# A change to a kernel

A Trainium2 kernel in raw Bass. Each change is traced through the code before it is run; then its result is given, and at the end why.

## The inputs

From the reference program:

~~~python
D_MODEL = 1024
BATCH = 1
SEQ = 256
DEPTH = 1
HEAD_DIM = 64
MIX_WIDTH = D_MODEL
ATT_HEADS = 8
GDN_HEADS = 8
ATT_WIDTH = ATT_HEADS * HEAD_DIM
GDN_WIDTH = GDN_HEADS * HEAD_DIM
MOBA_BLOCK = 256
MOBA_TOPK = 3
MOBA_QCHUNK = 32
GDN_CHUNK = 64
CONV_WIDTH = 4
D_FF = 4 * D_MODEL
REL_BUCKETS = 32
REL_MAX_EXACT = 16
REL_MAX_DIST = 128
EPS = 1e-6
IN_SIZES = [ATT_WIDTH, ATT_WIDTH, ATT_WIDTH, 3 * GDN_WIDTH, GDN_WIDTH, GDN_HEADS, GDN_HEADS]
IN_COLS = sum(IN_SIZES)
CONV_WIDTH_2 = D_MODEL
CONV_K = 3
RET_HEADS = 4
RET_QK_DIM = D_MODEL // RET_HEADS
RET_V_DIM = 2 * RET_QK_DIM
RET_QK = RET_HEADS * RET_QK_DIM
RET_V = RET_HEADS * RET_V_DIM
CHUNK = 128
ROPE_BASE = 10000.0
D_FF_2 = -(-8 * D_MODEL // (3 * 256)) * 256
IN_SIZES_2 = (CONV_WIDTH_2, CONV_WIDTH_2, CONV_WIDTH_2, RET_QK, RET_QK, RET_V, RET_V, D_MODEL, D_MODEL)
N_IN = sum(IN_SIZES_2)
_drawn_inputs = setup_inputs
def setup_inputs(seed=0):
    out = dict(first_inputs(seed))
    for name, value in second_inputs(seed + 1).items():
        if name != "x":
            out[name + "_2"] = value
    return out
def setup_inputs(seed=0):
    import zlib
    import numpy as np
    out = dict(_drawn_inputs(seed))
    spreads = {}
    factors = {'g_ret_2': 6.306, 'g_ffn_2': 3.732}
    for name, (base, spread) in spreads.items():
        noise = np.random.default_rng([zlib.crc32(name.encode()), seed]).standard_normal(out[name].shape)
        drawn = base * np.exp(spread * noise) if base else spread * noise
        out[name] = __import__('jax').numpy.asarray(drawn.astype(out[name].dtype))
    for name, factor in factors.items():
        out[name] = (out[name] * factor).astype(out[name].dtype)
    return out
~~~

## The kernel

This version passes the check below. Parts that the changes do not touch are left out, as marked.

~~~python
import math
from contextlib import ExitStack
import numpy as np
import concourse.bass as bass
from concourse import mybir
F32 = mybir.dt.float32
FR = mybir.dt.float32r
ALU = mybir.AluOpType
ACT = mybir.ActivationFunctionType
AXX = mybir.AxisListType.X
EPS = 1e-6
S = 256
# ... lines 13 to 18 left out
def buckets():
    d = np.arange(256)
    large = 16 + (np.log(np.maximum(d, 1).astype(np.float32) / np.float32(16))
# ... lines 22 to 28 stand in the diff
    i = np.arange(128)[:, None]
    j = np.arange(128)[None, :]
    low = (i // (2 * s) == j // (2 * s)) & (i // s % 2 == 1) & (j // s % 2 == 0)
    return (low | (i == j)).astype(np.float32)
def table_gdn():
    i = np.arange(128)[:, None]
    j = np.arange(128)[None, :]
    same = i // BASE == j // BASE
    parts = [(i <= j).astype(np.float32), -(i < j).astype(np.float32), np.ones((128, 128), np.float32),
# ... lines 38 to 65 left out
    b = np.maximum(m - n, 0).astype(np.float32).reshape(128, 512)
    return np.ascontiguousarray(np.concatenate([a, b], 1))
# ... lines 68 to 74 stand in the diff
    for i in range(2, 16):
        u += [("B", "w_up", 256 * i), ("A", "w_down", 2 * (i - 2))]
    u += [("A", "w_down", 28), ("A", "w_down", 30)]
    u += [("C", "w_in_2", 5120, k) for k in (0, 4)]
    for i in range(4):
        u += [("B", "w_in_2", 256 * i), ("B", "w_in_2", 2048 + 256 * i), ("B", "w_in_2", 1024 + 256 * i)]
    for i in range(4):
        u += [("B", "w_in_2", 3072 + 256 * i), ("B", "w_in_2", 4096 + 256 * i)]
# ... lines 83 to 111 left out
class Line:
    def __init__(self, sem):
        self.sem, self.at, self.strict = sem, {}, False
    def begin(self, e):
        self.e, self.n, self.met, self.arrivals = e, 0, {}, {}
    def tick(self, *names):
        self.n += 1
        for name in names:
            self.at[name] = self.n
        return 1
    def mark(self, name):
        self.at[name] = self.n
    def wait_ge(self, by, name):
        value = by.at[name] if self.strict else by.at.get(name, 1)
        if value and self.met.get(by, 0) < value:
            self.met[by] = value
            self.e.wait_ge(by.sem, value)
    def wait_dma(self, sem, value=16):
        if self.arrivals.get(sem, 0) < value:
            self.arrivals[sem] = value
            self.e.wait_ge(sem, value)
# ... lines 133 to 137 left out
def bc(a, n):
    return a.unsqueeze(2).broadcast_to([128, a.shape[1], n])
def rep(a, m):
    return a.unsqueeze(1).broadcast_to([128, m, a.shape[1]])
def cols(c):
    return slice(c * 512, c * 512 + 512)
def heads(a):
    return a.rearrange("p (h n) -> p h n", n=64)
def halves(a):
    return a.rearrange("p (a s) -> p a s", a=2)
# ... lines 148 to 159 left out
def memory(nc, top):
    M = Memory()
    def sb(stack, name, shape, dt=F32):
        return stack.enter_context(nc.sbuf_tensor("t_" + name, shape, dt))
    M.banks = top.enter_context(nc.psum_tensor("banks", [128, 8, 512], F32))
    M.bank = [M.banks[:, i, :] for i in range(8)]
    M.raw = sb(top, "raw", [128, RR, U])
    M.wh = sb(top, "wh", [128, HR, U], FR)
    M.wl = sb(top, "wl", [128, HR, U], FR)
    M.hx = sb(top, "hx", [128, 8, 2, S], FR)
    M.hh, M.hl = M.hx[:, :, 0, :], M.hx[:, :, 1, :]
    M.x = sb(top, "x", [128, 2, D])
    M.xt = sb(top, "xt", [128, 2, D])
    M.ident = sb(top, "ident", [128, 128])
    M.small = sb(top, "small", [128, 256])
    st = M.st = sb(top, "st", [128, 128])
    M.half = sb(top, "half", [128, 128])
    hold = sb(top, "hold", [128, 2048])
    M.wbc = hold[:, 0:1024]
    M.rest = M.wbc.rearrange("p (i n) -> p i n", i=2)
    M.junk, M.junk2 = hold[:, 1024:1536], hold[:, 1536:2048]
    M.ms, M.mp, M.part, M.xpart = st[:, 0:2], st[:, 2:4], st[:, 4:8], st[:, 8:12]
    M.lg, M.sp = st[:, 16:24], st[:, 24:32]
    M.mv, M.rs = st[:, 40:44].rearrange("p (n w) -> p n w", w=2), st[:, 44:46]
    with ExitStack() as p1:
        cin = M.cin = sb(p1, "cin", [128, 12, S + 3])
        cout = M.cout = sb(p1, "cout", [128, 12, S])
        tm = M.tm = sb(p1, "tm", [128, 2, 1536])
        kb = M.kb = sb(p1, "kb", [128, 2, 512])
        M.dU = sb(p1, "dU", [128, 16, 128])
        M.AT = hold[:].rearrange("p (s n) -> p s n", n=128)
        tab = M.tab = sb(p1, "tab", [128, 10, 128])
        gs = M.gs = sb(p1, "gs", [128, 256])
        M.rbc = sb(p1, "rbc", [128, S])[:]
        cin1 = cin[:].rearrange("p a b -> p (a b)")
        cout1 = cout[:].rearrange("p a s -> p (a s)")
        M.ng8 = kb[:, 0, 0:384]
        M.xT = cout1[:, 0:8 * S]
        M.X = cin1[:, 0:1024].rearrange("p (s n) -> p s n", s=16)
        M.sq = cin1[:, 0:2048]
        M.zz = cin1[:, 2048:3072].rearrange("p (t n) -> p t n", t=2)
        M.nearby = M.xt[:].rearrange("p t (s n) -> p (t s) n", n=128)
        M.XT = M.xt[:, 0, :].rearrange("p (s n) -> p s n", n=64)
        fold = tab[:, 7:10, :].rearrange("p a n -> p (a n)")
        M.levels = [fold[:, 64 * l:64 * l + 64] for l in range(len(LEVELS))]
        M.same64, M.eye64 = fold[:, 192:256], fold[:, 256:320]
# ... lines 206 to 212 stand in the diff
        M.sa1, M.eb1, M.sn = gs[:, 0:16], gs[:, 16:32], gs[:, 32:48]
        M.ea, M.beta, M.graw, M.gcum = gs[:, 48:56], gs[:, 56:72], gs[:, 72:88], gs[:, 88:104]
        M.fold = gs[:, 208:224]
        M.eg, M.kdx, M.rn, M.so = gs[:, 104:120], gs[:, 120:136], gs[:, 136:168], gs[:, 176:192]
        M.ab_ = M.ng8[:, 0:128].rearrange("p (s i) -> p s i", i=BASE)
        M.xc = M.ng8[:, 128:256].rearrange("p (s i) -> p s i", i=BASE)
        M.pr = M.ng8[:, 256:384].rearrange("p (s i) -> p s i", i=BASE)
        M.co = M.sq[:, 1024:2048]
        M.Ug = [heads(kb[:, g, :]) for g in range(2)]
        M.zt = cout1[:, 0:1024].rearrange("p (c n) -> p c n", c=2)
        M.vn, M.S1 = tm[:, 1, 0:512], tm[:, 1, 512:768]
        M.o_all = M.sq[:, 0:1024].rearrange("p (c n) -> p c n", c=2)
        M.qs, M.r1 = M.sq[:, 1024:1536], M.sq[:, 1536:2048]
        M.osq = kb[:].rearrange("p c n -> p (c n)")
        with ExitStack() as pa:
            M.qT = sb(pa, "qT", [128, 4, S])
            M.kTa = sb(pa, "kTa", [128, 4, S])
            M.va = sb(pa, "va", [128, 2, 512])
            M.P = sb(pa, "P", [128, 2, 384])
# ... lines 232 to 240 left out
        M.up = sb(p2, "up", [128, 2, 512])
        M.tail = sb(p2, "tail", [128, 2, 512])
        M.rl = sb(p2, "rl", [128, 2, 512])
        M.sqb = sb(p2, "sqb", [128, 2, 512])
        M.mh = sb(p2, "mh", [128, 6, S], FR)
        M.ml = sb(p2, "ml", [128, 6, S], FR)
    with ExitStack() as p3:
        M.ya = sb(p3, "ya", [128, 2, D])
        M.Dm = sb(p3, "Dm", [128, 4, 512])
        M.vv = sb(p3, "vv", [128, 2, 512])
# ... lines 251 to 261 left out
        M.gt = sb(p3, "gt", [128, 4, S])
        M.rt = sb(p3, "rt", [128, 2, 512])
        M.ry = sb(p3, "ry", [128, 4, S])
        M.rh = sb(p3, "rh", [128, 4, S], FR)
        M.rlo = sb(p3, "rlo", [128, 4, S], FR)
        M.sg = sb(p3, "sg", [128, 2, 2, 512])
        M.gh = sb(p3, "gh", [128, 8, S], FR)
        M.gl_ = sb(p3, "gl_", [128, 8, S], FR)
        M.bn = sb(p3, "bn", [128, 2, 8])
    with ExitStack() as p4:
        M.gl = sb(p4, "gl", [128, 2, 512])
        M.gsum = sb(p4, "gsum", [128, 2, 512])
        M.usum = sb(p4, "usum", [128, 2, 512])
        M.gtail = sb(p4, "gtail", [128, 2, 512])
        M.utail = sb(p4, "utail", [128, 2, 512])
        M.fh = sb(p4, "fh", [128, 4, S], FR)
        M.fl = sb(p4, "fl", [128, 4, S], FR)
    return M
def build(nc, A, out):
    with ExitStack() as top:
        M = memory(nc, top)
        PE, AC, DV, PO = (Line(top.enter_context(nc.semaphore(n + "_done"))) for n in ("pe", "act", "dve", "pool"))
        raw_in = [top.enter_context(nc.semaphore(f"raw_in{i}")) for i in range(RR)]
        LD = {n: top.enter_context(nc.semaphore("in_" + n)) for n in (
            "x0", "x1", "small", "ident", "tab", "onehot", "neg", "rbT", "scr", "skew", "post_mix", "post_mlp",
            "dist", "rope", "g_final", "pre", "wab", *(f"T{h}" for h in range(8)), *(f"xT{p}" for p in range(4)),
            *(f"W{i}_{p}" for i, n in PIECES.items() for p in range(n - 1)))}
        s_out = top.enter_context(nc.semaphore("out_written"))
        at = {}
        H, W = (M.hh, M.hl), (M.wh, M.wl)
        bank, st, gs, tab, ident = M.bank, M.st, M.gs, M.tab, M.ident
# ... lines 293 to 297 left out
        def tensor(e):
# ... lines 299 to 301 left out
            def take(tile, b=None):
                if b is None:
                    b = 4 + turn[0] % 4
                    turn[0] += 1
                at[tile] = b
                return b
# ... lines 308 to 310 left out
            def drain(b, by, name):
                free[b] = (by, name)
            def next_unit():
                i = unit[0]
                unit[0] += 1
                return i
            def all_of(by, name):
                return lambda k: q.wait_ge(by, name)
# ... lines 319 to 326 stand in the diff
                opened(b)
                order = [(c, k, n) for c in range(2) for k in range(8) for n in range(3)]
                for n_, (c, k, n) in enumerate(order):
                    w, a = ((0, 0), (0, 1), (1, 0))[n]
                    m = e.matmul(bank[b][:, c * S:c * S + S], W[w][:, h, k * 256 + c * 128:k * 256 + c * 128 + 128],
                                 H[a][:, k, :], start=k == 0 and n == 0, stop=k == 7 and n == 2)
                    if mid and n_ == 23:
                        mid()
                m.then_inc(q.sem, q.tick(tile, ("unit", i)))
                drain(b, by, name)
            def pieced_unit(tile, by, name, mid=None):
                b, i = take(tile), next_unit()
                assert PLAN[i][0] == "B" and i in PIECES, (i, PLAN[i], tile)
# ... lines 340 to 352 left out
                drain(b, by, name)
            def wide_unit(tile, arrived, by, name, mid=None, pair=None):
# ... lines 355 to 359 left out
                assert PLAN[i][0] == "B" and b % 2 == 0, (i, PLAN[i], tile)
# ... lines 361 to 379 left out
                drain(b, by, name)
                drain(b + 1, by, name)
# ... lines 382 to 432 left out
            def c_block(name, arrived, drains, mid=None, banks=(None, None)):
# ... lines 434 to 440 left out
            def constants(n):
                q.wait_ge(PO, "half")
# ... lines 443 to 473 left out
            def gates_unit():
                b = take("ab", 1)
                opened(b)
                q.wait_ge(PO, "wab")
# ... lines 478 to 485 left out
            def bias_row():
# ... lines 487 to 490 left out
                e.matmul(bank[b][0:8, 0:384], M.rb, M.oh, start=True, stop=True).then_inc(q.sem, q.tick("bias"))
                drain(b, DV, "row")
            def roots():
                b = take("roots", 3)
                opened(b)
                q.wait_dma(LD["ident"])
                for t in range(2):
                    q.wait_ge(PO, ("rstd", "in", t))
                    m = e.matmul(bank[b][:, t * 128:t * 128 + 128], M.ms[:, t:t + 1].broadcast_to([128, 128]), ident[:],
                                 start=True, stop=True)
# ... lines 501 to 507 stand in the diff
                for c in range(2):
                    m = e.matmul(bank[b][:, c * 16:c * 16 + 16], M.ab[:, c * 128:c * 128 + 128], M.fold, start=True,
                                 stop=True)
                m.then_inc(q.sem, q.tick("gates"))
                drain(b, DV, "eb")
            def token_major(w):
                for c in range(2):
                    b = take(("tm", w, c), 2 * w + c if w < 2 else None)
# ... lines 516 to 519 left out
                    m.then_inc(q.sem, q.tick(("tm", w, c)))
                    drain(b, AC, ("sq" if w < 2 else "tm", w, c))
            def queries_and_keys():
                token_major(0)
                token_major(1)
# ... lines 525 to 531 stand in the diff
                elif u == 1:
                    gates()
                    roots()
                elif u == 3:
                    b = take("sums")
                    opened(b)
                    q.wait_dma(LD["tab"])
                    q.wait_ge(DV, "graw")
                    e.matmul(bank[b][:, 0:16], M.triu, M.graw, start=True, stop=True)
                    e.matmul(bank[b][:, 16:32], M.ones, M.graw, start=True, stop=True).then_inc(q.sem, q.tick("sums"))
                    drain(b, DV, "kdx0")
                    for g in range(4):
                        b = take(("decay", g), g)
                        opened(b)
                        for i in range(4):
                            s = 4 * g + i
# ... lines 548 to 556 stand in the diff
                    b = take(("kT", c, w))
                    opened(b)
                    q.wait_ge(DV, name)
                    for a in range(4):
# ... lines 561 to 570 stand in the diff
                    r = slice(64 * w, 64 * w + 64)
                    e.matmul(bank[b][:, 0:128], M.qT[r, p, 0:128], M.kTa[r, p, 0:128], start=True, stop=True)
                for w, b in enumerate(bs):
                    r = slice(64 * w, 64 * w + 64)
                    e.matmul(bank[b][:, 128:384], M.qT[r, p, 128:256], M.kTa[r, p, :], start=True,
                             stop=True).then_inc(q.sem, q.tick(("S", 2 * p + w)))
                    drain(b, DV, ("P", 2 * p + w))
# ... lines 578 to 598 left out
            for g in range(0, 8, 2):
                bs = [take(("KQ", g + w), None if g < 4 else g + w - 4) for w in range(2)]
                q.wait_ge(AC, ("kT", 1, 2))
# ... lines 602 to 643 left out
            for l in range(len(LEVELS)):
                for g in range(2):
# ... lines 646 to 652 left out
                    drain(b, DV, ("Ug", l, g))
# ... lines 654 to 663 left out
                for g in range(2):
                    b = take(("R", l, g))
                    opened(b)
                    q.wait_ge(DV, ("Ug", l, g))
# ... lines 668 to 907 left out
            def added_back(t):
                for c in range(2):
                    drain(2 * t + c, DV, ("add", "ffn", t, c))
# ... lines 911 to 956 left out
        def scalar(e):
# ... lines 958 to 960 left out
            def hi(upto):
                while done[0] < min(upto + 1, len(PLAN)):
# ... lines 963 to 968 left out
                    e.copy(M.wh[:, h, :], M.raw[:, r, :]).then_inc(q.sem, q.tick(("hi", i)))
            def next_unit():
                hi(unit[0] + AHEAD)
                unit[0] += 1
            def hi_piece(p, parts):
                i, n = done[0], U // parts
                done[0] += p == parts - 1
                if p < PIECES.get(i, 1) - 1:
                    q.wait_dma(LD[f"W{i}_{p}"])
# ... lines 978 to 981 left out
                e.copy(M.wh[:, i % HR, p * n:p * n + n], M.raw[:, i % RR, p * n:p * n + n]).then_inc(
                    q.sem, q.tick(("hi", i, p), *[("hi", i)] * (p == parts - 1)))
# ... lines 984 to 986 left out
            def square_of(a, o, name):
                q.wait_ge(q, "junk")
                e.activation(M.junk, a, ACT.Square, scale=1.0 / 32, accum_out=o).then_inc(q.sem, q.tick(name, "junk"))
            q.at["junk"] = 0
            def norm_x(g, t):
                norm_half(g, t, 0)
                norm_half(g, t, 1)
            def norm_half(g, t, c):
                q.wait_ge(DV, ("add", g, t, c))
                square_of(M.x[:, t, cols(c)], M.xpart[:, 2 * t + c:2 * t + c + 1], ("xsq", g, t, c))
            def scale_x(g, t):
                q.wait_ge(PO, ("rstd", g, t))
                e.activation(M.xt[:, t, cols(1)], M.x[:, t, cols(1)], ACT.Copy,
                             scale=M.ms[:, t:t + 1]).then_inc(q.sem, q.tick(("xn", g, t, 1)))
            def leading_of_x(g, t, k, w):
# ... lines 1002 to 1005 left out
                e.activation(M.hh[:, k, t * 128:t * 128 + 128], bank[at["turn", g, t, p]][:, c], ACT.Copy,
                             scale=w[:, k:k + 1]).then_inc(q.sem, q.tick(("xh", g, t, k)))
            def between(g, w, taken, dst):
                def squares(t, c):
                    q.wait_ge(PE, (("mix" if g == "mlp" else "mlp"), t, c))
                    if (t, c) == (1, 1):
                        q.wait_ge(DV, ("m", g, t, c))
                    square_of(bank[2 * t + c][:], M.part[:, 2 * t + c:2 * t + c + 1], ("psq", g, t, c))
# ... lines 1014 to 1026 left out
                for t in range(2):
                    q.wait_ge(PE, ("first", g, t))
                    e.copy(dst[:, t, :], bank[at["first", g, t]][:]).then_inc(q.sem, q.tick(taken(t)))
# ... lines 1030 to 1032 left out
            def leading_of_tokens(*ks):
                for k in ks:
                    q.wait_dma(LD["pre"])
                    q.wait_dma(LD[f"xT{k // 2}"])
                    e.activation(M.hh[:, k, :], M.xT[:, k * S:k * S + S], ACT.Copy,
                                 scale=par("pre_mix")[:, k:k + 1]).then_inc(q.sem, q.tick(("xh", "in", k)))
# ... lines 1039 to 1043 left out
                hi_piece(p, 4)
            q.wait_ge(PE, "ab")
# ... lines 1046 to 1052 stand in the diff
            hi_halves()
            cw = par("conv1").rearrange("p (a k) -> p a k", k=4)
            def silu_of(u):
                q.wait_ge(DV, ("tap", 2 * u + 1, 3))
                o = M.cout[:, 2 * u:2 * u + 2, :]
                e.activation(o, o, ACT.Silu).then_inc(q.sem, q.tick(("silu", u)))
            def token_major(w):
                for c in range(2):
                    b = at["tm", w, c]
                    q.wait_ge(PE, ("tm", w, c))
                    e.copy(M.tm[:, c, w * 512:w * 512 + 512], bank[b][:]).then_inc(q.sem, q.tick(("tm", w, c)))
                    if w < 2:
# ... lines 1065 to 1067 left out
                        e.activation(M.sq[:, o:o + 512], bank[b][:], ACT.Square).then_inc(
                            q.sem, q.tick(("sq", w, c)))
            for u in range(6):
# ... lines 1071 to 1074 left out
                elif u == 0:
                    q.wait_ge(DV, "sn0")
                    e.activation(M.sn, M.sn, ACT.Exp).then_inc(q.sem, q.tick("sn1"))
                    q.wait_ge(DV, "eb")
                    e.activation(M.eb1, M.eb1, ACT.Exp, scale=-1.0).then_inc(q.sem, q.tick("eb1"))
                    q.wait_dma(LD["small"])
# ... lines 1081 to 1102 stand in the diff
                    q.wait_ge(DV, "gc")
# ... lines 1104 to 1116 stand in the diff
            for c in range(2):
# ... lines 1118 to 1131 stand in the diff
                nm, sm = (gs[:, 192 + 4 * (h % 4) + a:194 + 4 * (h % 4) + a] for a in (0, 2))
                q.wait_ge(DV, ("nm", h))
                for i, (lo, hi_) in enumerate(((0, 128), (128, 384))):
                    e.activation(M.Ps[h % 4][:, lo:hi_], M.Ps[h % 4][:, lo:hi_], ACT.Exp, bias=nm[:, i:i + 1],
                                 accum_out=sm[:, i:i + 1]).then_inc(q.sem, q.tick(("exp", h)))
            def att_turn(p):
                for h in (2 * p, 2 * p + 1):
# ... lines 1139 to 1141 left out
                    e.copy(M.PTs[h % 4], bank[at["Pt", h]][:, 0:384]).then_inc(q.sem, q.tick(("PT", h)))
            def att_out(p):
                q.wait_ge(PE, ("PV", p))
                q.wait_ge(PE, "w_in read")
                e.copy(M.hh[:, p, :], bank[3][:, 0:256]).then_inc(q.sem, q.tick(("oh", p)))
            for i in range(2):
                q.wait_ge(PE, ("co", i))
                e.copy(M.co[:, i * 512:i * 512 + 512], bank[i][:]).then_inc(q.sem, q.tick(("co", i)))
# ... lines 1150 to 1152 left out
            for c in range(2):
                q.wait_ge(PE, ("va", c))
                e.activation(M.va[:, c, :], bank[at["va", c]][:], ACT.Copy,
                             scale=M.ms[:, c:c + 1]).then_inc(q.sem, q.tick(("va", c)))
# ... lines 1157 to 1159 left out
            for g in range(2):
                q.wait_ge(PE, ("Xt", g))
                e.copy(M.X[:, 8 * g:8 * g + 8, :], heads(bank[at["Xt", g]][:])).then_inc(q.sem, q.tick(("X", 0, g)))
                att_exp(2 + g)
            att_out(0)
            for l in range(len(LEVELS)):
                if l:
                    for g in range(2):
                        q.wait_ge(PE, ("Xi", l, g))
                        e.copy(M.XT[:, 8 * g:8 * g + 8, :], heads(bank[at["Xi", l, g]][:])).then_inc(
# ... lines 1170 to 1173 left out
                for g in range(2):
                    q.wait_ge(PE, ("R", l, g))
                    e.copy(dst[:, 8 * g:8 * g + 8, :], heads(bank[at["R", l, g]][:])).then_inc(
# ... lines 1177 to 1183 left out
            def first_half(c):
# ... lines 1185 to 1187 left out
                e.copy(M.vn[0:64, :], bank[at["v", c]][0:64, :]).then_inc(q.sem, q.tick(("y1", c)))
            def second_half(c):
                q.wait_ge(PE, ("vm", c))
                e.copy(M.vn[64:128, :], bank[at["v", c]][64:128, :]).then_inc(q.sem, q.tick(("v", c)))
# ... lines 1192 to 1198 left out
            e.copy(M.S1, bank[at["s1"]][:, 0:256]).then_inc(q.sem, q.tick("s1"))
            def gated_norm(c, name):
                q.wait_ge(DV, name)
                e.activation(M.osq[:, c * 512:c * 512 + 512], M.o_all[:, c, :], ACT.Square,
                             scale=0.125).then_inc(q.sem, q.tick(("osq", c)))
            def turn_y(c):
                q.wait_ge(PE, ("ty", c))
                e.copy(M.hh[:, 4:8, c * 128:c * 128 + 128], quarters(bank[at["ty", c]][:])).then_inc(
# ... lines 1207 to 1218 left out
            def tail(i):
# ... lines 1220 to 1223 left out
                e.copy(halves(M.tail[:, q_, :]), both(M.banks, at["f", i], 1)).then_inc(q.sem, q.tick(("tail", i)))
            def leading(i):
# ... lines 1226 to 1229 left out
                e.copy(M.mh[:, 2 * r:2 * r + 2, :].rearrange("p a s -> p (a s)"), M.sqb[:, q_, :]).then_inc(
                    q.sem, q.tick(("mh", i)))
            for i in range(2, 16):
# ... lines 1233 to 1239 left out
                if i == 9:
                    q.wait_ge(DV, "sp0")
                    e.activation(M.sp, M.sp, ACT.Exp).then_inc(q.sem, q.tick("sp1"))
                    q.wait_ge(q, "sp1")
                    e.activation(M.sp, M.sp, ACT.Ln, bias=1.0).then_inc(q.sem, q.tick("sp2"))
# ... lines 1245 to 1251 left out
            def rest(tile, seen):
# ... lines 1253 to 1257 left out
                e.copy(halves(M.rest[:, s, :]), both(M.banks, at[tile], 1)).then_inc(q.sem, q.tick((tile, "rest")))
            for i in range(4):
# ... lines 1260 to 1266 left out
                e.copy(M.yh[:, 2 * i:2 * i + 2, :], M.cv[:, i % 2]).then_inc(q.sem, q.tick(("cyh", i)))
# ... lines 1268 to 1354 left out
            for by in (PE, DV, PO):
                q.wait_ge(by, "ffn")
            for i in range(11):
# ... lines 1358 to 1362 left out
                e.copy(halves(M.gtail[:, q_, :]), both(M.banks, at["fg", i], 1)).then_inc(q.sem, q.tick(("gtail", i)))
# ... lines 1364 to 1367 left out
                e.copy(halves(M.utail[:, q_, :]), both(M.banks, at["fu", i], 1)).then_inc(q.sem, q.tick(("utail", i)))
# ... lines 1369 to 1371 left out
                e.copy(M.fh[:, 2 * q_:2 * q_ + 2, :].rearrange("p a s -> p (a s)"), M.gl[:, q_, :]).then_inc(
# ... lines 1373 to 1377 left out
            for t in range(2):
                norm_x("out", t)
                q.wait_ge(DV, ("xg", t, 0))
                q.wait_ge(PO, ("rstd", "out", t))
                e.activation(M.xt[:, t, 0:384], M.xt[:, t, 0:384], ACT.Copy, scale=M.ms[:, t:t + 1]).then_inc(
                    q.sem, q.tick(("out", t)))
            assert done[0] == len(PLAN)
        def vector(e):
# ... lines 1386 to 1388 left out
            def lo(upto):
                while done[0] < min(upto + 1, len(PLAN)):
# ... lines 1391 to 1395 left out
                    e.tensor_tensor(M.wl[:, h, :], M.raw[:, r, :], M.wh[:, h, :].bitcast(F32),
                                    ALU.subtract).then_inc(q.sem, q.tick(("lo", i)))
            def next_unit():
                lo(unit[0] + AHEAD)
                unit[0] += 1
            def lo_piece(p, parts):
                i, n = done[0], U // parts
                done[0] += p == parts - 1
                if p < PIECES.get(i, 1) - 1:
                    q.wait_dma(LD[f"W{i}_{p}"])
# ... lines 1406 to 1409 left out
                e.tensor_tensor(M.wl[:, i % HR, a], M.raw[:, i % RR, a], M.wh[:, i % HR, a].bitcast(F32),
                                ALU.subtract).then_inc(q.sem, q.tick(("lo", i, p), *[("lo", i)] * (p == parts - 1)))
            def tt(o, a, b, op, *names):
                return e.tensor_tensor(o, a, b, op).then_inc(q.sem, q.tick(*names))
            def ts(o, a, s1, s2, op0, op1, *names):
                if op1 is None:
                    return e.tensor_scalar(o, a, s1, None, op0).then_inc(q.sem, q.tick(*names))
                return e.tensor_scalar(o, a, s1, s2, op0, op1).then_inc(q.sem, q.tick(*names))
            def stt(o, a, s, b, op0, op1, *names):
                return e.scalar_tensor_tensor(out=o, in0=a, scalar=s, in1=b, op0=op0,
                                              op1=op1).then_inc(q.sem, q.tick(*names))
            def norm_x(g, t):
                q.wait_ge(AC, ("xsq", g, t, 1))
                stt(M.ms[:, t:t + 1], M.xpart[:, 2 * t:2 * t + 1], EPS, M.xpart[:, 2 * t + 1:2 * t + 2], ALU.add,
                    ALU.add, ("ms", g, t))
            def scale_x(g, t):
                q.wait_ge(PO, ("rstd", g, t))
# ... lines 1427 to 1447 left out
            def post_half(g, t, c):
                q.wait_ge(PO, ("post", g, t))
# ... lines 1450 to 1473 left out
            def trailing_of_tokens(*ks):
                for k in ks:
                    q.wait_dma(LD["pre"])
                    q.wait_dma(LD[f"xT{k // 2}"])
# ... lines 1478 to 1499 stand in the diff
            lo_piece(0, 2)
            lo_piece(1, 2)
            cw = par("conv1").rearrange("p (a k) -> p a k", k=4)
            rq, rk = (M.rn.rearrange("p (c w h) -> p c w h", c=2, w=2)[:, :, w, :] for w in range(2))
            q.wait_ge(PE, "gates")
            q.wait_dma(LD["small"])
            pv = halves(bank[at["gates"]][:, 0:32])
            for c in range(2):
                q.wait_ge(PO, ("rstd", "in", c))
                stt(M.sa[:, c, :], pv[:, c, 0:8], M.ms[:, c:c + 1], par("dt_bias"), ALU.mult, ALU.add, "sa")
            for c in range(2):
                ts(M.eb[:, c, :], pv[:, c, 8:16], M.ms[:, c:c + 1], None, ALU.mult, None, "eb")
            q.wait_ge(q, "sa")
            stt(M.sn, M.sa1, -1.0, M.sa1, ALU.mult, ALU.min, "sn0")
# ... lines 1514 to 1521 stand in the diff
            q.wait_ge(PE, "bias")
            q.wait_dma(LD["onehot"])
# ... lines 1524 to 1530 stand in the diff
                    q.wait_ge(q, "eb2")
                    e.reciprocal(M.beta, M.eb1).then_inc(q.sem, q.tick("beta"))
                    q.wait_ge(AC, "sn2")
                    stt(M.sn, M.sa1, 0.0, M.sn, ALU.max, ALU.add, "sn3")
                    q.wait_ge(q, "sn3")
# ... lines 1536 to 1550 stand in the diff
                        q.wait_ge(AC if k == 1 else q, ("tap", a, k - 1))
                        stt(M.cout[:, a, :], M.cin[:, a, k:k + S], cw[:, a, k:k + 1], M.cout[:, a, :], ALU.mult,
                            ALU.add, ("tap", a, k))
                if u == 3:
                    q.wait_ge(PE, "sums")
                    b = at["sums"]
# ... lines 1557 to 1569 stand in the diff
                q.wait_ge(AC, ("tm", 1, c))
                tt(heads(M.tm[:, c, 512:1024]), heads(M.tm[:, c, 512:1024]), bc(rk[:, c, :], 64), ALU.mult, ("nk", c))
                q.wait_ge(q, ("nk", c))
                tt(heads(M.kb[:, c, :]), heads(M.tm[:, c, 512:1024]), bc(M.beta[:, 8 * c:8 * c + 8], 64), ALU.mult,
                   ("kb", c))
# ... lines 1575 to 1584 stand in the diff
                P = M.Ps[h % 4]
                q.wait_ge(PE, ("S", h))
# ... lines 1587 to 1593 stand in the diff
                q.wait_ge(q, ("nm0", h))
                ts(nm, nm, -1.0, None, ALU.mult, None, ("nm", h))
            def att_norm(h):
                sm = gs[:, 194 + 4 * (h % 4):196 + 4 * (h % 4)]
# ... lines 1598 to 1600 left out
                for i, (l, r) in enumerate(((0, 128), (128, 384))):
# ... lines 1602 to 1614 left out
            q.wait_ge(q, ("AT", 7))
            tt(M.nearby, M.AT, rep(M.near, 16), ALU.mult, "near")
            q.wait_ge(q, "near")
# ... lines 1618 to 1622 left out
            q.wait_ge(q, "ab_")
# ... lines 1624 to 1634 left out
            e.tensor_copy(M.xc, rep(M.delta, 16)).then_inc(q.sem, q.tick(("xc0", 0)))
# ... lines 1636 to 1673 left out
            for which, dst in enumerate((M.r1, M.qs)):
# ... lines 1675 to 1678 left out
                if which == 0:
                    q.wait_ge(q, ("onto", 0, 1))
                    q.wait_ge(PO, ("vb", 1))
                    tt(M.r1, M.tm[:, 1, 1024:1536], M.r1, ALU.subtract, "r1")
            next_unit()
            def gated_norm(c):
                o, so = M.o_all[:, c, :], M.so[:, c * 8:c * 8 + 8]
                q.wait_ge(AC, ("osq", c))
                e.tensor_reduce(so, heads(M.osq[:, c * 512:c * 512 + 512]), AXX, ALU.add).then_inc(
# ... lines 1688 to 1694 left out
                q.wait_ge(PO, ("so", c))
                tt(heads(o), heads(o), bc(so, 64), ALU.mult, ("on", c))
                q.wait_ge(q, ("on", c))
                q.wait_ge(PO, ("zw", 1))
# ... lines 1699 to 1838 left out
            for h in range(4):
# ... lines 1840 to 1872 left out
                for u in range(2):
                    q.wait_ge(PE, ("rtt", h, u))
                    q.wait_ge(PO, ("gt", h, 3))
# ... lines 1876 to 1928 left out
            for by in (PE, AC, PO):
                q.wait_ge(by, "ffn")
# ... lines 1931 to 1950 left out
            for t in range(2):
                for c in range(2):
# ... lines 1953 to 1956 left out
                    q.wait_ge(q, ("add", "out", t, c))
                    tt(M.xt[:, t, cols(c)], d, M.wbc[:, cols(c)], ALU.mult, ("xg", t, c))
                norm_x("out", t)
                q.wait_ge(PO, ("rstd", "out", t))
# ... lines 1961 to 1963 left out
        def gpsimd(e):
            q = PO
            q.begin(e)
            def tt(o, a, b, op, *names):
                return e.tensor_tensor(o, a, b, op).then_inc(q.sem, q.tick(*names))
# ... lines 1969 to 1971 left out
            def rstd(g, t):
                q.wait_ge(DV, ("ms", g, t))
                root(M.ms[:, t:t + 1], ("rstd", g, t))
            def load_T(h):
                skew, dst = A["skew"], M.Ts[h % 4]
                q.wait_dma(LD["skew"])
                if h >= 4:
                    q.wait_ge(DV, ("P", h - 4))
                e.dma_start(dst[:, 128:384], bass.AP(skew.tensor, h * 128 * 384 + 127,
                                                     [[383, 128], [1, 256]])).then_inc(LD[f"T{h}"], 16)
                e.dma_start(dst[:, 0:128], bass.AP(skew.tensor, h * 128 * 384 + 255,
                                                   [[383, 128], [1, 128]])).then_inc(LD[f"T{h}"], 16)
            e.memset(M.half[:], -0.5).then_inc(q.sem, q.tick("half"))
            e.memset(M.cin[:, :, 0:3], 0.0).then_inc(q.sem, q.tick("pad"))
# ... lines 1986 to 1990 left out
            o = M.wab.rearrange("p (k j) -> p k j", k=8)
            tt(o, o, bc(par("pre_mix"), 32), ALU.mult, "wab")
# ... lines 1993 to 2018 stand in the diff
                o = heads(M.tm[:, c, 1024:1536])
# ... lines 2020 to 2042 stand in the diff
            for c in range(2):
                q.wait_ge(DV, ("so1", c))
# ... lines 2045 to 2054 left out
            for by in (PE, AC, DV):
                q.wait_ge(by, "mix2")
# ... lines 2057 to 2066 left out
            for by in (PE, AC, DV):
                q.wait_ge(by, "conv done")
# ... lines 2069 to 2079 left out
            for by in (PE, AC, DV):
                q.wait_ge(by, "ffn")
# ... lines 2082 to 2084 left out
        def sync(e):
# ... lines 2086 to 2115 left out
            for t in range(2):
                for by, a in ((AC, slice(0, 384)), (DV, slice(384, 1024))):
                    q.wait_ge(by, ("out", t))
# ... lines 2119 to 2173 left out
~~~

## The check

Each version is built for the chip and then run in the instruction-level simulator with its race detector on. The run must end, and the outputs must be finite and agree with the reference within bounds. A version can fail by a data race, a semaphore race, a deadlock, NaN or inf, wrong values, a read of memory that it has not written, or a refusal by the build. The simulator fills memory that was never written with NaN and refuses most reads of bytes that still belong to an earlier tile.

## Change 1, to the kernel above

~~~diff
--- before.py
+++ after.py
@@ -22,7 +22,6 @@
                   / np.float32(math.log(128 / 16)) * np.float32(16)).astype(np.int32)
     return np.where(d < 16, d, np.minimum(large, 31))
 PIECES = {0: 4, 1: 4, 2: 2, 3: 2}
-BY_VECTOR = (0, 5)
 BASE = 8
 LEVELS = (8, 16, 32)
 def level_mask(s):
@@ -68,7 +67,7 @@
 def plan():
     u = [("B", "w_in", 1536 + 256 * i) for i in range(6)]
     u += [("C", "w_in", 3072, k) for k in (0, 4)]
-    u += [("B", "w_in", 256 * i) for i in range(4)]
+    u += [("B", "w_in", 256 * i) for i in (2, 3, 0, 1)]
     u += [("C", "w_in", 1024, k) for k in (0, 4)]
     u += [("A", "w_out", 2 * k) for k in range(4)]
     u += [("C", "w_up", 0, k) for k in (0, 4)]
@@ -206,7 +205,7 @@
         M.kT = cout1[:, 0:1024].rearrange("p (j s) -> p j s", j=4)
         M.kq = cout1[:, 1024:3072].rearrange("p (j c w n) -> p j c w n", j=4, c=2, w=2)
         M.kd = tm[:, 0, 0:512]
-        M.triu, M.nstrict, M.ones, M.near, M.same, delta, M.cap = (tab[:, i, :] for i in range(7))
+        M.triu, M.nstrict, M.ones, M.near, M.same, delta, _ = (tab[:, i, :] for i in range(7))
         M.delta = delta[:, 0:BASE]
         M.ab = M.dU[:, 0:2, :].rearrange("p a n -> p (a n)")
         M.sa, M.eb = (gs[:, i:i + 16].rearrange("p (c h) -> p c h", c=2) for i in (0, 16))
@@ -319,8 +318,8 @@
             def transpose(o, i):
                 q.wait_dma(LD["ident"])
                 return e.transpose(o, i, ident[:])
-            def b_unit(tile, by, name, mid=None):
-                b, i = take(tile), next_unit()
+            def b_unit(tile, by, name, mid=None, to=None):
+                b, i = take(tile, to), next_unit()
                 assert PLAN[i][0] == "B", (i, PLAN[i], tile)
                 h = i % HR
                 q.wait_ge(DV, ("lo", i))
@@ -501,7 +500,7 @@
                 m.then_inc(q.sem, q.tick("roots"))
                 drain(b, AC, "rbc")
             def gates():
-                b = take("gates", 2)
+                b = take("gates")
                 opened(b)
                 q.wait_ge(AC, "ab")
                 q.wait_ge(DV, "fold")
@@ -525,7 +524,7 @@
             constants(8)
             for u in range(6):
                 at_unit = pieced_unit if u < 4 else b_unit
-                at_unit(("conv", u), *((DV, ("cin", u, 1)) if u in BY_VECTOR else (AC, ("cq", u))),
+                at_unit(("conv", u), DV, ("cin", u),
                         mid=bias_row if u == 2 else queries_and_keys if u == 5 else None)
                 if u == 0:
                     gates_unit()
@@ -548,9 +547,9 @@
                             m = e.matmul(bank[b][:, i * 128:i * 128 + 128],
                                          M.graw[:, s:s + 1].broadcast_to([128, 128]), M.triu, start=True, stop=True)
                         m.then_inc(q.sem, q.tick(("decay", g)))
-                        drain(b, DV, ("dU", g))
+                        drain(b, AC, ("drop", g))
             c_block("z", x_in, [(AC, ("zz", t)) for t in range(2)], lambda: token_major(2))
-            b_unit(("qk", 0), AC, ("qk", 0))
+            b_unit(("qk", 0), DV, ("qk", 0), to=0)
             for c in range(2):
                 for w, (src, name) in enumerate(((M.tm[:, c, 512:1024], ("nk", c)), (M.kb[:, c, :], ("kb", c)),
                                                  (M.tm[:, c, 0:512], ("nq", c)))):
@@ -561,10 +560,11 @@
                         m = transpose(bank[b][:, a * 128:a * 128 + 128], src[:, a * 128:a * 128 + 128])
                     m.then_inc(q.sem, q.tick(("kT", c, w)))
                     drain(b, AC, ("kT", c, w))
-            b_unit(("qk", 1), AC, ("qk", 1))
+            b_unit(("qk", 1), DV, ("qk", 1), to=1)
             def att_scores(p):
                 bs = [take(("S", 2 * p + w)) for w in range(2)]
-                q.wait_ge(PO, ("qs", 2 + p // 2))
+                q.wait_ge(DV, ("qk", 1))
+                q.wait_ge(AC, ("qk", 3))
                 for b in bs:
                     opened(b)
                 for w, b in enumerate(bs):
@@ -1046,7 +1046,9 @@
             e.copy(M.ab, bank[at["ab"]][:, 0:S]).then_inc(q.sem, q.tick("ab"))
             for t in range(2):
                 q.wait_dma(LD[f"x{t}"])
-                square_of(M.x[:, t, cols(1)], M.xpart[:, 2 * t + 1:2 * t + 2], ("xsq", "in", t, 1))
+                q.wait_ge(q, "junk")
+                e.activation(M.AT[:, 8:16, :].rearrange("p s n -> p (s n)"), M.x[:, t, :], ACT.Square, scale=1.0 / 32,
+                             accum_out=M.xpart[:, t:t + 1]).then_inc(q.sem, q.tick(("xsq", t), "junk"))
             hi_halves()
             q.wait_ge(PE, "roots")
             e.copy(M.rbc, bank[at["roots"]][:, 0:S]).then_inc(q.sem, q.tick("rbc"))
@@ -1081,22 +1083,10 @@
                     e.activation(M.ea, par("A_log"), ACT.Exp).then_inc(q.sem, q.tick("ea"))
                     q.wait_ge(q, "sn1")
                     e.activation(M.sn, M.sn, ACT.Ln, bias=1.0).then_inc(q.sem, q.tick("sn2"))
-                if u in BY_VECTOR:
-                    by = DV
-                else:
-                    by = PO
-                    q.wait_ge(PE, ("conv", u))
-                    e.copy(M.cin[:, 2 * u:2 * u + 2, 3:], halves(bank[at["conv", u]][:])).then_inc(
-                        q.sem, q.tick(("cq", u)))
-                if u > 2:
-                    if u == 3:
-                        silu_of(0)
-                        silu_of(1)
-                    silu_of(u - 1)
+                q.wait_ge(DV, ("cin", u))
                 q.wait_ge(PO, "pad")
                 for i in range(2):
                     a = 2 * u + i
-                    q.wait_ge(by, ("cin", u, i))
                     e.activation(M.cout[:, a, :], M.cin[:, a, 0:S], ACT.Copy,
                                  scale=cw[:, a, 0:1]).then_inc(q.sem, q.tick(("tap", a, 0)))
                 if u == 3:
@@ -1104,13 +1094,28 @@
                     e.activation(M.eg, M.gcum, ACT.Exp).then_inc(q.sem, q.tick("eg"))
                     q.wait_ge(DV, "kdx0")
                     e.activation(M.kdx, M.kdx, ACT.Exp).then_inc(q.sem, q.tick("kdx"))
+                    for g in range(4):
+                        b = at["decay", g]
+                        q.wait_ge(PE, ("decay", g))
+                        for i in range(4):
+                            s = 4 * g + i
+                            e.activation(M.dU[:, s, :], bank[b][:, i * 128:i * 128 + 128], ACT.Relu, scale=-1.0,
+                                         bias=M.gcum[:, s:s + 1]).then_inc(q.sem, q.tick(("drop", g)))
+                    q.wait_ge(q, ("drop", 3))
+                    e.activation(M.dU[:], M.dU[:], ACT.Exp, scale=-1.0).then_inc(q.sem, q.tick("dexp"))
+                    silu_of(0)
+                    silu_of(1)
+                elif u == 4:
+                    silu_of(2)
+                    silu_of(3)
                 elif u == 5:
+                    silu_of(4)
                     silu_of(5)
             def qk(u):
                 next_unit()
                 q.wait_ge(PE, ("qk", u))
-                e.activation((M.qT, M.kTa)[u // 2][:, 2 * (u % 2):2 * (u % 2) + 2, :], halves(bank[at["qk", u]][:]),
-                             ACT.Copy, scale=(0.125, 1.0)[u // 2]).then_inc(q.sem, q.tick(("qk", u)))
+                e.activation(M.qT[:, 2 * (u % 2):2 * (u % 2) + 2, :], halves(bank[at["qk", u]][:]), ACT.Copy,
+                             scale=0.125).then_inc(q.sem, q.tick(("qk", u)))
             next_unit()
             token_major(2)
             next_unit()
@@ -1118,14 +1123,12 @@
                 q.wait_ge(PE, ("z", c))
                 q.wait_ge(PO, ("rstd", "in", c))
                 e.activation(M.zz[:, c, :], bank[at["z", c]][:], ACT.Silu, scale=M.ms[:, c:c + 1]).then_inc(q.sem, q.tick(("zz", c)))
-            q.wait_ge(DV, ("dU", 3))
-            e.activation(M.dU[:], M.dU[:], ACT.Exp).then_inc(q.sem, q.tick("dexp"))
-            qk(0)
+            next_unit()
             for c in range(2):
                 for w, dst in enumerate((M.kT[:, :, c * 128:c * 128 + 128], M.kq[:, :, c, 0, :], M.kq[:, :, c, 1, :])):
                     q.wait_ge(PE, ("kT", c, w))
                     e.copy(dst, quarters(bank[at["kT", c, w]][:])).then_inc(q.sem, q.tick(("kT", c, w)))
-            qk(1)
+            next_unit()
             qk(2)
             qk(3)
             def att_exp(h):
@@ -1478,22 +1481,14 @@
                     q.wait_ge(AC, ("xh", "in", k))
                     stt(M.hl[:, k, :], M.xT[:, k * S:k * S + S], par("pre_mix")[:, k:k + 1],
                         M.hh[:, k, :].bitcast(F32), ALU.mult, ALU.subtract, ("xl", "in", k))
-            def squares(t):
-                q.wait_dma(LD[f"x{t}"])
-                if t:
-                    q.wait_ge(q, ("xsq", "in", 0, 0))
-                e.scalar_tensor_tensor(out=M.junk2, in0=M.x[:, t, cols(0)], scalar=1.0 / 1024, in1=M.x[:, t, cols(0)],
-                                       op0=ALU.mult, op1=ALU.mult, accum_out=M.xpart[:, 2 * t:2 * t + 1]).then_inc(
-                                           q.sem, q.tick(("xsq", "in", t, 0)))
-                q.wait_ge(q, ("xsq", "in", t, 0))
-                norm_x("in", t)
             for p in range(4):
                 trailing_of_tokens(2 * p, 2 * p + 1)
                 lo_piece(p, 4)
             for p in range(4):
                 lo_piece(p, 4)
-            squares(0)
-            squares(1)
+            for t in range(2):
+                q.wait_ge(AC, ("xsq", t))
+                ts(M.ms[:, t:t + 1], M.xpart[:, t:t + 1], EPS, None, ALU.add, None, ("ms", "in", t))
             q.wait_dma(LD["ident"])
             e.tensor_reduce(M.fold, ident[:].rearrange("p (g j) -> p j g", g=4)[:, 16:32, :], AXX, ALU.add).then_inc(
                 q.sem, q.tick("fold"))
@@ -1514,8 +1509,7 @@
             def scaled(u):
                 q.wait_ge(PE, ("conv", u))
                 q.wait_ge(AC, "rbc")
-                tt(M.cin[:, 2 * u:2 * u + 2, 3:], halves(bank[at["conv", u]][:]), rep(M.rbc, 2), ALU.mult,
-                   ("cin", u, 0), ("cin", u, 1))
+                tt(M.cin[:, 2 * u:2 * u + 2, 3:], halves(bank[at["conv", u]][:]), rep(M.rbc, 2), ALU.mult, ("cin", u))
             scaled(0)
             lo_piece(0, 2)
             lo_piece(1, 2)
@@ -1524,7 +1518,10 @@
             q.wait_dma(LD["neg"])
             tt(M.rrow, bank[at["bias"]][0:8, 0:384], M.ng, ALU.add, "row")
             for u in range(6):
-                next_unit()
+                if u:
+                    scaled(u)
+                if u < 5:
+                    next_unit()
                 if u == 0:
                     q.wait_ge(AC, "eb1")
                     ts(M.eb1, M.eb1, 1.0, None, ALU.add, None, "eb2")
@@ -1536,15 +1533,6 @@
                     q.wait_ge(AC, "ea")
                     stt(M.graw.rearrange("p (c h) -> p c h", c=2), M.sn.rearrange("p (c h) -> p c h", c=2), -1.0,
                         rep(M.ea, 2), ALU.mult, ALU.mult, "graw")
-                elif u == 5:
-                    scaled(5)
-                    for c in range(2):
-                        for w in range(2):
-                            q.wait_ge(AC, ("sq", w, c))
-                    e.tensor_reduce(M.rn, heads(M.sq), AXX, ALU.add).then_inc(q.sem, q.tick("rn0"))
-                    q.wait_ge(q, "rn0")
-                    ts(rq, rq, EPS, 64.0, ALU.add, ALU.mult, "rn1")
-                    ts(rk, rk, EPS, None, ALU.add, None, "rn1")
                 for k in range(1, 4):
                     for i in range(2):
                         a = 2 * u + i
@@ -1557,13 +1545,18 @@
                     e.tensor_copy(M.gcum, bank[b][:, 0:16]).then_inc(q.sem, q.tick("gc"))
                     q.wait_ge(q, "gc")
                     tt(M.kdx, bank[b][:, 16:32], M.gcum, ALU.subtract, "kdx0")
-                    for g in range(4):
-                        b = at["decay", g]
-                        q.wait_ge(PE, ("decay", g))
-                        for i in range(4):
-                            s = 4 * g + i
-                            stt(M.dU[:, s, :], bank[b][:, i * 128:i * 128 + 128], M.gcum[:, s:s + 1], M.cap,
-                                ALU.subtract, ALU.min, ("dU", g))
+                elif u == 4:
+                    q.wait_ge(AC, "dexp")
+                    tt(M.dU[:], M.dU[:], rep(M.triu, 16), ALU.mult, "dU")
+                elif u == 5:
+                    next_unit()
+                    for c in range(2):
+                        for w in range(2):
+                            q.wait_ge(AC, ("sq", w, c))
+                    e.tensor_reduce(M.rn, heads(M.sq), AXX, ALU.add).then_inc(q.sem, q.tick("rn0"))
+                    q.wait_ge(q, "rn0")
+                    ts(rq, rq, EPS, 64.0, ALU.add, ALU.mult, "rn1")
+                    ts(rk, rk, EPS, None, ALU.add, None, "rn1")
             next_unit()
             q.wait_ge(PO, "rn")
             for c in range(2):
@@ -1575,10 +1568,15 @@
             next_unit()
             for c in range(2):
                 tt(heads(M.tm[:, c, 0:512]), heads(M.tm[:, c, 0:512]), bc(rq[:, c, :], 64), ALU.mult, ("nq", c))
-            q.wait_ge(AC, "dexp")
+            def keys(u):
+                q.wait_ge(PE, ("qk", u))
+                tt(M.kTa[:, 2 * u:2 * u + 2, :], halves(bank[at["qk", u]][:]), rep(M.rbc, 2), ALU.mult, ("qk", u))
+            keys(0)
+            q.wait_ge(q, "dU")
             tt(M.AT, M.dU[:], rep(M.nstrict, 16), ALU.mult, "dS")
             next_unit()
             next_unit()
+            keys(1)
             def att_scores(h):
                 nm = gs[:, 192 + 4 * (h % 4):194 + 4 * (h % 4)]
                 parts = ((0, 128), (128, 384))
@@ -1587,7 +1585,9 @@
                 if h >= 4:
                     q.wait_ge(PE, ("Pt", h - 4))
                 q.wait_dma(LD[f"T{h}"], 32)
-                tt(P, bank[at["S", h]][:, 0:384], M.Ts[h % 4], ALU.add, ("P", h))
+                for i, (l, r) in enumerate(parts):
+                    stt(P[:, l:r], bank[at["S", h]][:, l:r], M.ms[:, i:i + 1], M.Ts[h % 4][:, l:r], ALU.mult, ALU.add,
+                        ("P", h))
                 q.wait_ge(q, ("P", h))
                 for i, (l, r) in enumerate(parts):
                     e.tensor_reduce(nm[:, i:i + 1], P[:, l:r], AXX, ALU.max).then_inc(q.sem, q.tick(("nm0", h)))
@@ -1993,26 +1993,12 @@
             rstd("in", 0)
             rstd("in", 1)
             e.dma_start(tab[:], A["tab"].rearrange("p (a n) -> p a n", n=128)).then_inc(LD["tab"], 16)
-            def scaled_sums(u):
-                for i in range(2):
-                    o = M.cin[:, 2 * u + i, 3:]
-                    q.wait_ge(AC, ("cq", u))
-                    q.wait_ge(AC, "rbc")
-                    tt(o, o, M.rbc, ALU.mult, ("cin", u, i))
-            scaled_sums(1)
             q.wait_ge(DV, "row")
             e.dma_start(A["scr"], M.rrow).then_inc(LD["scr"], 16)
-            scaled_sums(2)
             q.wait_dma(LD["scr"])
             e.dma_start(A["skew"], bass.AP(A["scr"].tensor, 0, [[384, 8], [0, 128], [1, 384]])).then_inc(LD["skew"], 16)
-            scaled_sums(3)
-            scaled_sums(4)
             load_T(0)
             load_T(1)
-            def scaled(u):
-                o = (M.qT, M.kTa)[u // 2][:, 2 * (u % 2):2 * (u % 2) + 2, :]
-                q.wait_ge(AC, ("qk", u))
-                tt(o, o, rep(M.rbc, 2), ALU.mult, ("qs", u))
             q.wait_ge(DV, "rn1")
             root(M.rn, "rn")
             for c in range(2):
@@ -2020,23 +2006,18 @@
                 q.wait_ge(AC, ("tm", 2, c))
                 q.wait_ge(DV, "beta")
                 tt(o, o, bc(M.beta[:, 8 * c:8 * c + 8], 64), ALU.mult, ("vb", c))
+            q.wait_ge(AC, ("kT", 1, 2))
+            q.wait_ge(AC, "kdx")
+            tt(heads(M.kd), heads(M.tm[:, 0, 512:1024]), bc(M.kdx[:, 0:8], 64), ALU.mult, "kd")
+            q.wait_ge(DV, "ab_")
+            for h in range(2, 8):
+                load_T(h)
+            q.wait_ge(DV, ("Ug", 2, 1))
             for c in range(2):
                 z = heads(M.zz[:, c, :])
                 q.wait_ge(AC, ("zz", c))
                 q.wait_dma(LD["small"])
                 tt(z, z, rep(par("gdn_w"), 8), ALU.mult, ("zw", c))
-            scaled(0)
-            q.wait_ge(AC, ("kT", 1, 2))
-            q.wait_ge(AC, "kdx")
-            tt(heads(M.kd), heads(M.tm[:, 0, 512:1024]), bc(M.kdx[:, 0:8], 64), ALU.mult, "kd")
-            scaled(1)
-            scaled(2)
-            q.wait_ge(DV, "ab_")
-            load_T(2)
-            load_T(3)
-            scaled(3)
-            for h in range(4, 8):
-                load_T(h)
             for by in (PE, AC, DV):
                 q.wait_ge(by, "attention")
             e.dma_start(M.wbc, A["post_mix"].partition_broadcast(128)).then_inc(LD["post_mix"], 16)
~~~

### Trace

1. Hunks in order.
- `BY_VECTOR` goes. `plan()` reorders w_in units 8..11 to columns 512, 768, 0, 256.
- `M.cap` is unbound.
- `b_unit` gains `to`. "gates" moves from bank 2 to the rotation over 4..7.
- PE: conv units drain by DV `("cin", u)`, decay banks 0..3 by AC `("drop", g)`. qk 0/1 go to banks 0/1, drained by DV. Score waits become DV `("qk", 1)` and AC `("qk", 3)`.
- AC: whole-row squares into `M.AT[:, 8:16]` with `xpart[:, t]`; the cq copies go; Relu plus Exp build `dU`; the silu calls move; qk only for 2 and 3.
- DV: `ms` from `xpart`, `scaled(u)` for all u, `next_unit` moved, `dU` times `triu`, `keys(0/1)`, stt scores with `M.ms`.
- PO: all scaling goes; `load_T(2..7)` and `zw` are reordered, with a wait on `("Ug", 2, 1)`.

2. Plan and names. Units 8, 9 are now k columns (512..1023) and 10, 11 are q columns. DV writes `M.kTa[:, 2 * u:2 * u + 2, :]` for u=0,1. AC writes `M.qT[:, 2 * (u % 2):...]` for u=2,3, giving 0:2 and 2:4. All of qT and kTa is covered.

3. Is attention scaling the same? Before: q·0.125·rbc and k·rbc. Now k·rbc, q·0.125, and the score is multiplied by `M.ms[:, i:i + 1]`. PE puts queries 0..127 in columns 0:128 and queries 128..255 in 128:384; `parts` pairs i=0 and i=1 with these, so the per-partition scalar is the query's rstd. T is added after. DV has already waited on PO `("rstd", "in", c)`. One PSUM input only. `("P", h)` ticks twice and waiters use the last tick. Closed.

4. Squares. scale 1/32 squared is 1/1024, summed over 1024 columns: the mean. `M.AT[:, 8:16, :]` is hold[1024:2048], the former junk and junk2. For t=1 the "junk" wait orders the second write. DV adds EPS after `("xsq", t)`; PO `rstd` waits `("ms", "in", t)`, which still ticks. DV's later write of `M.AT` follows its wait on both xsq. Is there a cycle? AC reaches the squares after PE "ab", which needs conv0 and PO "wab"; conv0's pieces are made before DV waits on xsq. Gates needs "fold", issued after `ms`; roots needs rstd. None of those precede "ab". Closed.

5. Conv loop on DV. `scaled(0)` waits conv 0 and AC "rbc"; rbc follows roots, which PE issues after conv 1, whose `lo` pieces are done. u=1: `scaled(1)`, then `next_unit`; u=4: `scaled(4)` needs lo(4), and earlier trips reached lo(3+AHEAD); u=5 needs lo(5), reached lo(4+AHEAD). With AHEAD at least 1 this closes; its value is left out. Count: five calls plus one in the u==5 branch, six as before.

6. Could conv 5 and the silu moves cycle? The mid of conv 5 transposes cout 0..7, needing silu 0..3. AC issues silu 0,1 at u=3 and 2,3 at u=4, needing `("tap", 7, 3)` at most and `("cin", 4)`. None needs conv 5. AC at u=5 waits `("cin", 5)`, which DV issues after conv 5. silu 4 and 5 follow before `token_major(2)`. DV's reduce needs AC sq, which needs PE tm, not cin 5 in the printed lines. No cycle.

7. Conv operands. DV reads PSUM and `rep(M.rbc, 2)`, writes columns 3 onward of cin; AC tap 0 waits `("cin", u)` and PO "pad". DV taps wait AC tap 0, so the pad reaches them too. xT lies under cout 0..7; DV has read xT before its first cin, so AC's tap writes are ordered.

8. Decay. For partition p, column j: Relu(gcum_p − gcum_j), then exp of its negative: exp(min(gcum_j − gcum_p, 0)). Multiplying by `triu` (i<=j) zeroes the other half. No infinity can form, since the exponent is at most 0. AC waits "gc" and `("decay", g)`; Exp waits `("drop", 3)`; DV waits "dexp", and its triu read follows PE "sums", which waited LD["tab"]. `M.ab` shares dU[0:2]; PE read it in gates before decay, and the Trainium skill's TensorE page has matmuls completing in program order, so AC's wait on decay covers that read. AT waits q "dU". Closed; consumers of `M.cap` or of old names in left-out lines cannot be seen.

9. Banks. Suppose the rotation starts at 4: conv0 4, conv1 5, gates 6, conv2 7; bias, if it rotates, 4, waiting cin 0, which needs only roots, already issued. Reuses wait for cin 1, "eb", cin 2, each reached without the later PE work. Decay banks 0..3 are released by AC drops before tm 0..3. qk 0 in bank 0 waits `("sq", 0, 0)`, qk 1 in bank 1 waits `("sq", 0, 1)`. The PSUM page warns of collisions per bank and quadrant; `opened` precedes each printed write and the readers of the banks named here have their drains. The rotation shifts by −1 net; `wide_unit` asserts `b % 2 == 0`, but how it picks b is left out, so nothing is charged there.

10. Keys. `keys(0)` comes after eight DV `next_unit` calls, so lo(7+AHEAD) covers unit 8; the nk, kb and nq that PE's transposes need are issued before it. `keys(1)` waits for unit 9, after kT transposes drained by AC, which reads kT after zz without needing keys. No cycle.

11. Scores wait. Would AC `("qk", 3)` be waited for before PE issues unit 11? The calls of `att_scores` and of qk 2/3 on PE are left out. AC copies qk 2 and qk 3 back to back before any exp, which is consistent with both units coming first. Nothing printed shows a cycle.

12. Pool. `load_T(4..7)` wait `("P", 0..3)`; T0..T3 are issued before, so DV can make those. Then the wait on `("Ug", 2, 1)`: does DV need anything Pool issues later? The printed wait on zw is in `gated_norm`, after r1; kd and vb are issued earlier. Ug(2,1) is the last of three levels and PE uses that name. zz is cin1[2048:3072], apart from sq and X, so it survives until zw. Removing `scaled_sums` removes cq waits ahead of `load_T(0)`; it still waits skew, hence "row" and PE bias. Where Ts lies is left out.

13. Weighing. No printed line yields a fault. The riskiest new access is the in-place `dU` chain over AC and DV, closed by the waits on `("drop", 3)`, "dexp" and q "dU". The next is the PE score read of qT and kTa, closed by its two new waits. Left over are the hidden call order of scores and the hidden bank parity. The forecast is a pass.

Verdict before the run: it passes the check (chance of passing: 77 in 100).

### Result

The version passed the check.

## Why change 1 passed

A near version produced NaN or inf:

~~~text
NonfiniteError: dt.float32@banks_set+384:[[4096, 128], [1, 128]]_acted has 506 nonfinite elements, 3.08837890625%
~~~

From that version to this one:

~~~diff
--- before.py
+++ after.py
@@ -207,5 +207,4 @@
         M.kd = tm[:, 0, 0:512]
         M.triu, M.nstrict, M.ones, M.near, M.same, delta, _ = (tab[:, i, :] for i in range(7))
-        M.ngc = gs[:, 224:240]
         M.delta = delta[:, 0:BASE]
         M.ab = M.dU[:, 0:2, :].rearrange("p a n -> p (a n)")
@@ -549,5 +548,5 @@
                                          M.graw[:, s:s + 1].broadcast_to([128, 128]), M.triu, start=True, stop=True)
                         m.then_inc(q.sem, q.tick(("decay", g)))
-                        drain(b, AC, ("dexp", g))
+                        drain(b, AC, ("drop", g))
             c_block("z", x_in, [(AC, ("zz", t)) for t in range(2)], lambda: token_major(2))
             b_unit(("qk", 0), DV, ("qk", 0), to=0)
@@ -1096,5 +1095,4 @@
                     q.wait_ge(DV, "kdx0")
                     e.activation(M.kdx, M.kdx, ACT.Exp).then_inc(q.sem, q.tick("kdx"))
-                    q.wait_ge(DV, "ngc")
                     for g in range(4):
                         b = at["decay", g]
@@ -1102,6 +1100,8 @@
                         for i in range(4):
                             s = 4 * g + i
-                            e.activation(M.dU[:, s, :], bank[b][:, i * 128:i * 128 + 128], ACT.Exp,
-                                         bias=M.ngc[:, s:s + 1]).then_inc(q.sem, q.tick(("dexp", g)))
+                            e.activation(M.dU[:, s, :], bank[b][:, i * 128:i * 128 + 128], ACT.Relu, scale=-1.0,
+                                         bias=M.gcum[:, s:s + 1]).then_inc(q.sem, q.tick(("drop", g)))
+                    q.wait_ge(q, ("drop", 3))
+                    e.activation(M.dU[:], M.dU[:], ACT.Exp, scale=-1.0).then_inc(q.sem, q.tick("dexp"))
                     silu_of(0)
                     silu_of(1)
@@ -1546,9 +1546,7 @@
                     q.wait_ge(q, "gc")
                     tt(M.kdx, bank[b][:, 16:32], M.gcum, ALU.subtract, "kdx0")
-                    ts(M.ngc, M.gcum, -1.0, None, ALU.mult, None, "ngc")
                 elif u == 4:
-                    for g in range(4):
-                        q.wait_ge(AC, ("dexp", g))
-                    tt(M.dU[:], M.dU[:], rep(M.triu, 16), ALU.min, "dU")
+                    q.wait_ge(AC, "dexp")
+                    tt(M.dU[:], M.dU[:], rep(M.triu, 16), ALU.mult, "dU")
                 elif u == 5:
                     next_unit()
~~~

The easiest place to break was the decay factor, whose exponential is now formed over whole 128×128 blocks before the mask. `M.graw` is a softplus times `M.ea` with a minus sign, so `M.gcum` falls along a chunk and gcum_j − gcum_p is positive for j < p.

The passing lines clamp first. `ACT.Relu, scale=-1.0, bias=M.gcum[:, s:s + 1]` gives max(gcum_p − gcum_j, 0), and `ACT.Exp, scale=-1.0` then has an exponent of at most 0. `rep(M.triu, 16), ALU.mult` zeroes finite numbers only.

The near version ran `ACT.Exp` straight from PSUM with `bias=M.ngc[:, s:s + 1]`, where `M.ngc` is −gcum, and left the unwanted half to `ALU.min` with `M.triu`. The message names an activation on the banks at +384, 128 columns wide: likely bank 0, i = 3, so s = 3. It counts 506 of 16384 elements (3.088%), which fits an overflow in only the part of the j < p half (8128 elements) where gcum_j − gcum_p is largest.

The later min would map inf to 0, but the simulator rejects the activation's own output; that rule comes from the message. The near version on a chip is not run. Before the change, `ALU.subtract, ALU.min` with `M.cap` limited the exponent ahead of Exp.

The trace in hindsight. Step 8 decided it: it derived exp(min(gcum_j − gcum_p, 0)) and closed with "the exponent is at most 0", which is exactly what the near version lacked. The recount agrees: units 8 and 9 hold columns 512 and 768, `keys(0)` follows eight `next_unit` calls, and the rotation shifts by −1. Steps 5 and 10 assumed a left-out AHEAD of at least 1; step 6 assumed which `cout` slices the transposes take; step 9 left the bank choice of `wide_unit` open; step 11 rested on unseen `att_scores` calls. The pass settles, for the simulator, the bank parity, the score order and the unseen users of `M.cap`.

To carry over. When a change moves a mask from before an exponential to after it, check the sign of the exponent in the half that the mask will discard, since the simulator here rejects inf in the intermediate even if a later min would remove it.
